# A change to a kernel

A Trainium2 kernel in raw Bass. Each change is traced through the code before it is run; then its result is given, and at the end why.

## The inputs

From the reference program:

~~~python
D_MODEL = 1024
BATCH = 1
SEQ = 1024
DEPTH = 1
DEC_BATCH = 8
DEC_SEQ = 16
PAST_LEN = 128
CHUNK = 64
EPS = 1e-6
NEG_INF = -1e30
GDN_HEADS = 4
GDN_DK = 128
GDN_DV = 128
GDN_CONV = 4
GDN_QK = GDN_HEADS * GDN_DK
GDN_V = GDN_HEADS * GDN_DV
GDN_CONV_CH = 2 * GDN_QK + GDN_V
SWA_HEADS = 4
SWA_KV_HEADS = 2
SWA_GROUP = SWA_HEADS // SWA_KV_HEADS
SWA_HD = 64
WINDOW = 128
WIN_CHUNKS = WINDOW // CHUNK
SWA_Q = SWA_HEADS * SWA_HD
SWA_KV = SWA_KV_HEADS * SWA_HD
SC_WIDTH = 256
SC_CONV = 3
MEM_TOKENS = 256
MEM_HEADS = 4
MEM_HD = D_MODEL // MEM_HEADS
D_FF = 2816
FFN_CONV = 3
IN_SIZES = (GDN_CONV_CH, GDN_V, GDN_HEADS, GDN_HEADS, SWA_Q, SWA_KV, SWA_KV, SC_WIDTH, SC_WIDTH, SC_WIDTH)
D_IN = GDN_CONV_CH + GDN_V + 2 * GDN_HEADS + SWA_Q + 2 * SWA_KV + 3 * SC_WIDTH
MIX_WIDTH = GDN_V + SWA_Q + SC_WIDTH
kernel_name = "hymba_gdn_swa_shortconv_streaming_step"
~~~

The reference program's inputs, by name, type and shape:

~~~text
x_prompt: float32 [1, 1024, 1024]
x_sample: float32 [8, 16, 1024]
mem_prompt: float32 [1, 256, 1024]
state_gdn: float32 [1, 8, 4, 128, 128]
state_gdn_conv: float32 [1, 8, 3, 1536]
cache_swa_k: float32 [1, 8, 128, 2, 64]
cache_swa_v: float32 [1, 8, 128, 2, 64]
state_sc_conv: float32 [1, 8, 2, 256]
cache_mem_k: float32 [1, 8, 256, 4, 256]
cache_mem_v: float32 [1, 8, 256, 4, 256]
state_ffn_conv: float32 [1, 8, 2, 5632]
norm_mix_g: float32 [1, 1024]
w_in: float32 [1, 1024, 3336]
w_gdn_conv: float32 [1, 4, 1536]
gdn_a_log: float32 [1, 4]
gdn_dt_bias: float32 [1, 4]
gdn_norm_g: float32 [1, 128]
swa_q_norm_g: float32 [1, 64]
swa_k_norm_g: float32 [1, 64]
swa_sinks: float32 [1, 4]
w_sc_conv: float32 [1, 3, 256]
w_o: float32 [1, 1024, 1024]
norm_mem_g: float32 [1, 1024]
mem_in_norm_g: float32 [1, 1024]
w_mq: float32 [1, 1024, 1024]
w_mk: float32 [1, 1024, 1024]
w_mv: float32 [1, 1024, 1024]
mem_q_norm_g: float32 [1, 256]
mem_k_norm_g: float32 [1, 256]
w_mo: float32 [1, 1024, 1024]
norm_ffn_g: float32 [1, 1024]
w_up: float32 [1, 1024, 5632]
w_ffn_conv: float32 [1, 3, 5632]
w_down: float32 [1, 2816, 1024]
~~~

## The kernel

This version passes the check below. Parts that the changes do not touch are left out, as marked.

~~~python
from contextlib import ExitStack
import concourse.bass as bass
from concourse import mybir
F32 = mybir.dt.float32
F32R = mybir.dt.float32r
ALU = mybir.AluOpType
ACT = mybir.ActivationFunctionType
AX = mybir.AxisListType
P = 128
D = 1024
KD = D // P
TP = 1024
NB, TB = 8, 16
TS = NB * TB
T = TP + TS
NT = T // P
PT = TP // P
NP = 3
TC = T // NP
PP = TP - 2 * TC
# ... lines 21 to 26 left out
FF = 2816
NF = FF // P
MEM = 256
SWA_HD = 64
V_MIX, V_MEM, V_MIN, V_FFN, V_MQ, V_GN, V_SQ, V_SK, V_GC, V_SC, V_FC = 0, 8, 16, 24, 32, 34, 35, 36, 37, 85, 91
# ... lines 32 to 34 left out
def xp_sample(buf, w, lo, n):
    s = TB + w - 1
    a = TP + w - 1
    return buf[:, a:a + NB * s].rearrange("p (b s) -> p b s", s=s)[:, :, lo:lo + n]
def seqs(ap):
    return ap.rearrange("p (b s) -> p b s", s=TB)
# ... lines 41 to 53 left out
    def sem(self, name):
        return self.stack.enter_context(self.nc.semaphore(name))
# ... lines 56 to 62 left out
    def sem(self, name):
        s = super().sem(name)
        self.sems.append(s)
        return s
# ... lines 67 to 83 left out
def setup(nc, C, A, ffn_old, ahead):
    with C.phase() as ph:
# ... lines 86 to 90 left out
        ffn_banks = ph.psum("ffn_old_t", [P, 2, 22, 16])
        loaded, ffn_landed, ready, turned, ffn_turned, copied = (ph.sem(f"s0_{n}") for n in (
# ... lines 93 to 127 left out
        def _(pool):
            step = stepper(pool, pool_step)
# ... lines 130 to 151 left out
def stepper(pool, sem):
    steps = 0
    def step(ins):
# ... lines 155 to 163 left out
    step(nc.gpsimd.affine_select(out=v, in_=one, compare_op=ALU.is_ge, fill=0.0, base=0,
                                 pattern=[[-s, P // s], [0, s]], channel_multiplier=1))
    step(nc.gpsimd.affine_select(out=v, in_=v, compare_op=ALU.is_ge, fill=0.0, base=s - 1,
                                 pattern=[[s, P // s], [0, s]], channel_multiplier=-1))
def masks(nc, C, blocks, pool, sem):
    step = stepper(pool, sem)
# ... lines 170 to 174 left out
        step(nc.gpsimd.affine_select(out=C.upto[:, kind, :], in_=blocks[:, k, :], compare_op=ALU.is_ge,
                                     fill=0.0, base=0, pattern=[[1, P]], channel_multiplier=-1))
        step(nc.gpsimd.affine_select(out=C.after[:, kind, :], in_=blocks[:, k, :], compare_op=ALU.is_gt,
                                     fill=0.0, base=0, pattern=[[-1, P]], channel_multiplier=1))
    for c in range(2):
        at = slice(64 * c, 64 * c + 64)
# ... lines 181 to 188 left out
def norm_turn(nc, C, tag, src, n_tiles, gain_col, out, out_lo=None, landed=(), ahead=None, with_masks=False,
              sums=None, split_first=None, room=None):
    with C.phase() as ph:
        group = 3 if n_tiles % 3 == 0 else n_tiles
        ng = n_tiles // group
        W = group * P
# ... lines 195 to 204 left out
        banks = ph.psum(f"{tag}_banks", [P, 4, 512])
        blocks = room[:, 7 * D:7 * D + 7 * P].rearrange("p (k c) -> p k c", k=7) if with_masks else None
        summed, rooted, inverted, scaled, turned, high, low = (
# ... lines 208 to 220 left out
        def _(act):
# ... lines 222 to 234 left out
            def turned_out(g):
                for k in range(KD):
                    i = g * KD + k
                    act.wait_ge(turned, i + 1)
                    nc.scalar.activation(out[:, k, g * W:g * W + W], banks[:, i % 4, 0:W], ACT.Copy,
                                         scale=C.vec[:, gain_col + k:gain_col + k + 1]).then_inc(high, 1)
# ... lines 241 to 246 left out
        def _(dve):
            def scale(g):
# ... lines 249 to 279 left out
class NormParts:
    GROUP, RING = 3, 4
    def __init__(self, nc, C, ph, tag, src, sums, gain_col, hi, lo, xn, banks):
        self.nc, self.C, self.src, self.sums, self.gain_col = nc, C, src, sums, gain_col
        self.hi, self.lo, self.banks = hi, lo, banks
        self.xn = xn.rearrange("p (i t d) -> p i t d", i=2, t=self.GROUP)
        self.root, self.inv = (ph.sb(f"{tag}_{n}", [P, NT]) for n in ("root", "inv"))
        self.rooted, self.inverted, self.scaled, self.turned, self.high, self.low = (
            ph.sem(f"{tag}_{n}") for n in ("rooted", "inverted", "scaled", "turned", "high", "low"))
# ... lines 289 to 295 left out
    def scale(self, dve, g):
# ... lines 297 to 315 left out
        k, cols, bank, gain = self.part(i)
# ... lines 317 to 319 left out
        k, cols, bank, gain = self.part(i)
# ... lines 321 to 343 left out
class FeatureWeights:
# ... lines 345 to 347 left out
        self.hi, self.lo = (C.sb(f"{tag}_w_{n}", [P, 2, KD, P], F32R, side="right") for n in ("hi", "lo"))
        self.landed = [C.sem(f"{tag}_w_landed{r}") for r in range(self.RING)]
        self.high, self.split = C.sem(f"{tag}_w_high"), C.sem(f"{tag}_w_split")
        self.dram = w_dram.rearrange("(k p) c -> p k c", p=P)
        self.columns = columns
    def load(self, sp, n):
        at = 0
# ... lines 355 to 390 left out
    tiles += [("conv", HEADS * j + h, [(512 * j + P * h, P)]) for j in (1, 0, 2) for h in range(HEADS)]
# ... lines 392 to 398 left out
GROUPS = ((PT, NT), (0, 4), (4, PT))
# ... lines 400 to 408 left out
class Blocks:
    def __init__(self, room):
# ... lines 411 to 414 left out
        self.xp = part(0, 2 * xp_len(4)).rearrange("p (a b) -> p a b", a=2)
        at = 2 * xp_len(4)
# ... lines 417 to 419 left out
        self.tail = part(at + 320, 54).rearrange("p (a b) -> p a b", a=2)
# ... lines 421 to 431 left out
def in_projection(nc, C, A, O, M, hi, lo, weights, spill, scratch):
# ... lines 433 to 435 left out
    at = {(kind, i): n for n, (kind, i, _) in enumerate(tiles)}
# ... lines 437 to 440 left out
    convs = [(n, i) for n, (kind, i, _) in enumerate(tiles) if kind == "conv"]
# ... lines 442 to 444 left out
    with C.phase() as ph:
        w_hi, w_lo, high, split = weights.hi, weights.lo, weights.high, weights.split
        R = M["blocks"]
        xp, y, old, tail, new_s, new_p = R.xp, R.y, R.old, R.tail, R.new_s, R.new_p
# ... lines 449 to 456 left out
        g, beta, up, tail_up, bu, gc = (M[n] for n in ("g", "beta", "up", "tail", "beta_up", "gc"))
        banks = ph.psum("proj_banks", [P, NP, 512])
# ... lines 459 to 526 left out
        def _(pe):
# ... lines 528 to 534 left out
            def turn_state(m):
                W = 3 if m < 2 else 4
# ... lines 537 to 589 left out
                    if n >= 1 and tiles[n - 1][0] == "conv":
                        turn_state(padded_of["conv", tiles[n - 1][1]])
# ... lines 592 to 622 left out
        def _(act):
# ... lines 624 to 673 left out
            def copy_v(e):
                act.wait_ge(v_turned, e + 1)
                for h in range(HEADS):
                    ins = nc.scalar.activation(kv[:, 4 + h, cols_of(e)], v_bank[:, h, :], ACT.Copy,
                                               scale=beta[:, tile_of(e), h:h + 1])
# ... lines 679 to 726 left out
                if n >= 1 and tiles[n - 1][0] == "conv":
# ... lines 728 to 733 left out
        def _(pool):
            def store_state(m):
                W = 3 if m < 2 else 4
# ... lines 737 to 751 left out
            for pad in range(14):
                W = 3 if pad < 2 else 4
# ... lines 754 to 784 left out
        def _(dve):
# ... lines 786 to 792 left out
            def taps(W, pad, vec0, stride):
                nonlocal steps
                L = xp_len(W) - (W - 1)
# ... lines 796 to 808 left out
            def gather_tail(m):
                W = 3 if m < 2 else 4
# ... lines 811 to 815 left out
            def save_state(m):
                W = 3 if m < 2 else 4
# ... lines 818 to 875 left out
            def eliminate(a, b):
                L, Y = square_of(R.tri), square_of(R.sol)
                for j in range(a, b):
# ... lines 879 to 881 left out
                    now = Y[:, 0:done, j + 1:B32]
                    stepped(nc.vector.tensor_tensor(now, now, part, ALU.subtract))
            def eliminate_sample():
                H = TB
                two_l, two_y = (buf.rearrange("p (b x) -> p b x", x=528)[:, :, 0:512].rearrange("p b (c r) -> p b c r", r=B32)
                                for buf in (R.tri, R.sol))
                for j in range(H - 1):
# ... lines 889 to 893 left out
                    now = two_y[:, :, 0:done, j + 1:H]
# ... lines 895 to 973 left out
def delta_scan(nc, C, A, O, M, spill, gc_by_head, ahead):
    q, kv, beta, tail, bu, dec = M["q"], M["kv"], M["beta"], M["tail"], M["beta_up"], M["gc_pairs"]
    R = M["blocks"]
    S_TILE = PT
    N = 2 * PT
    with C.phase() as ph:
        up = ph.sb("decay_up", [P, 3, HEADS, P])
# ... lines 981 to 988 left out
        S, Sg, u = (ph.sb(n, [P, HEADS, P]) for n in ("state", "state_decayed", "u"))
# ... lines 990 to 995 left out
        banks = [ph.psum(f"gdn_bank_{n}", [P, HEADS, P]) for n in range(8)]
# ... lines 997 to 1049 left out
        def _(pe):
# ... lines 1051 to 1115 left out
            def sample_o():
                for c in range(2):
                    now, other = rows_of(c)
# ... lines 1119 to 1139 left out
            def state_update(e, c):
                n = 2 * (e - 1) + c
                now, _ = rows_of(c)
# ... lines 1143 to 1149 left out
            def outputs(e, c):
                now, other = rows_of(c)
# ... lines 1152 to 1318 left out
        def _(pool):
            def masked(g):
                lo, hi = GROUPS[g]
# ... lines 1322 to 1334 left out
            def one_wq(b):
                slot = one[:, b % 2].rearrange("p h (a c) -> p h a c", a=2)
                c, now = b // 4, slice(TB * (b % 4), TB * (b % 4) + TB)
# ... lines 1338 to 1388 left out
        def _(dve):
# ... lines 1390 to 1417 left out
            def sample_u(c):
                now, _ = rows_of(c)
# ... lines 1420 to 1430 left out
            def new_u(e, c):
                n = 2 * (e - 1) + c
                now, _ = rows_of(c)
# ... lines 1434 to 1487 left out
def attention(nc, C, tag, scale, hide, sinks, scores, sample_scores, values, dest, loads=None, buffers=None,
# ... lines 1489 to 1491 left out
    with C.phase() as ph:
# ... lines 1493 to 1638 left out
        def _(act):
# ... lines 1640 to 1648 left out
            def exponentials(t):
# ... lines 1650 to 1655 left out
                for h in range(HEADS):
                    nc.scalar.activation(p[:, i, h, :], src[:, i, h, :], ACT.Exp, bias=nm[:, i, h:h + 1],
                                         scale=factor[:, t, h:h + 1] if factor is not None else 1.0 if hide else scale,
# ... lines 1659 to 1694 left out
        for to, name in ((self.k, "cache_swa_k"), (self.v, "cache_swa_v")):
            sp.dma_start(to[:], self.A[name][0].rearrange("b k h d -> k b (h d)")).then_inc(self.landed, 16)
PAIRS, PAIR_RING, RAW_RING = 2 * KD, 5, 4
# ... lines 1698 to 1702 left out
def window_and_memory(nc, C, A, O, M, ahead):
    sq, sk, sv = M["swa_q"], M["swa_k"], M["swa_v"]
    mem, mem_v, kT, kT_scratch = M["mem"], M["mem_v"], M["mem_k_t"], M["mem_k_scratch"]
    scale = float(SWA_HD) ** -0.5
    tile_at = [NT - 1] + list(range(NT - 1))
    last = NT - 1
    with C.phase() as ph:
# ... lines 1710 to 1722 left out
        w_hi, w_lo = (ph.sb(f"mkv_w_{n}", [P, PAIR_RING, 2, 512], F32R) for n in ("hi", "lo"))
        a_hi, a_lo = (ph.sb(f"mkv_act_{n}", [P, KD, MEM], F32R) for n in ("hi", "lo"))
# ... lines 1725 to 1757 left out
        def _(sp):
# ... lines 1759 to 1770 left out
            for j, (k, v) in enumerate((("p_swa_k", "p_swa_v"), ("s_swa_k", "s_swa_v"))):
                for name, at in ((k, k_rows[:, j, :]), (v, v_rows[:, PT - 1 + j, :])):
                    sp.dma_start(O[name][0].rearrange("b t h d -> (b t) (h d)"), at).then_inc(stored, 16)
# ... lines 1774 to 1786 left out
        def _(pe):
# ... lines 1788 to 1869 left out
            def output(i):
                t = tile_at[i]
                now = pT[:, i % 2]
# ... lines 1873 to 1928 left out
        def _(dve):
# ... lines 1930 to 1936 left out
            def low(f):
# ... lines 1938 to 1940 left out
                nc.vector.scalar_tensor_tensor(a_lo[:, f, :], bank[:, MEM * j:MEM * j + MEM], C.vec[:, V_MIN + f:V_MIN + f + 1],
                                               a_hi[:, f, :].bitcast(F32), ALU.mult, ALU.subtract).then_inc(m_low, 1)
            def weights_low(j):
                dve.wait_ge(w_high, j + 1)
                nc.vector.tensor_tensor(w_lo[:, j % PAIR_RING], raw[:, j % RAW_RING], w_hi[:, j % PAIR_RING].bitcast(F32),
                                        ALU.subtract).then_inc(split_dve, 1)
            def maxima(i):
# ... lines 1948 to 1961 left out
                nc.vector.tensor_tensor(es[:, b], C.sinks[:], mx[:, b], ALU.subtract).then_inc(max_step, 1)
                nc.vector.tensor_scalar(nm[:, b], mx[:, b], -1.0, None, ALU.mult).then_inc(max_step, 1)
            def denominators(i):
                b = i % 2
                dve.wait_ge(exp_done, EXPS * (i + 1))
                nc.vector.tensor_tensor(den[:, b], den[:, b], es[:, b], ALU.add).then_inc(den_step, 1)
# ... lines 1968 to 1975 left out
            def normalize_keys():
                dve.wait_ge(k_rooted, 1)
                nc.vector.tensor_scalar(k_mean[:], k_sums[:], 1.0 / 256, EPS, ALU.mult, ALU.add).then_inc(k_refined, 1)
# ... lines 1979 to 1982 left out
                nc.vector.scalar_tensor_tensor(k_inv[:], k_step[:], 1.5, k_inv[:], ALU.add, ALU.mult).then_inc(k_refined, 1)
# ... lines 1984 to 1988 left out
            def copy_keys(n):
                dve.wait_ge(k_turned, n + 1)
                nc.vector.tensor_tensor(kT[:, 2 * n:2 * n + 2, :], work[:, (2 + n) % 4].rearrange("p (a b) -> p a b", a=2),
                                        over(C.vec[:, V_MQ:V_MQ + 2], MEM), ALU.mult).then_inc(k_copied, 1)
# ... lines 1993 to 2033 left out
        def _(act):
            def root(r):
                act.wait_ge(summed, r + 1)
                nc.scalar.activation(logs[:, r, :].rearrange("p (n c) -> p n c", n=NP), row_bank(r)[:, :, 0:TC], ACT.Ln,
                                     scale=1.0 / SWA_HD, bias=C.eps[:, 0:1]).then_inc(logged, 1)
                act.wait_ge(logged, r + 1)
                nc.scalar.activation(logs[:, r, :], logs[:, r, :], ACT.Exp, scale=-0.5).then_inc(rooted, 1)
            def high(f):
# ... lines 2042 to 2046 left out
            def weights_high(j):
# ... lines 2048 to 2051 left out
                nc.scalar.activation(w_hi[:, j % PAIR_RING], raw[:, j % RAW_RING], ACT.Copy).then_inc(w_high, 1)
            def rows_out(g):
                m, c, t = g // 4, (g // 2) % 2, g % 2
                act.wait_ge(multiplied, KD * (g + 1))
                nc.scalar.activation(outs[m][:, t, 512 * c:512 * c + 512], m_flat, ACT.Copy).then_inc(m_copied, 1)
# ... lines 2057 to 2063 left out
            def copy_turned(i):
# ... lines 2065 to 2067 left out
                nc.scalar.activation(pT[:, i % 2], t_bank, ACT.Copy).then_inc(turned_copied, 1)
            def key_lengths():
# ... lines 2070 to 2077 left out
                nc.scalar.activation(k_logs[:], k_sums[:], ACT.Ln, scale=1.0 / 256, bias=C.eps[:, 0:1]).then_inc(k_logged, 1)
                act.wait_ge(k_logged, 1)
                nc.scalar.activation(k_inv[:], k_logs[:], ACT.Exp, scale=-0.5).then_inc(k_rooted, 1)
            nc.scalar.preload_act_table_set("natural_log_exp_and_others")
            act.wait_ge(v_turned, 1)
            nc.scalar.activation(v_rows[:, 0:8, :], t_bank, ACT.Copy).then_inc(v_copied, 1)
# ... lines 2084 to 2090 left out
            nc.scalar.activation(m_logs[:], m_sums[:], ACT.Ln, scale=1.0 / D, bias=C.eps[:, 0:1]).then_inc(m_logged, 1)
            act.wait_ge(m_logged, 1)
            nc.scalar.activation(m_inv[:], m_logs[:], ACT.Exp, scale=-0.5).then_inc(m_rooted, 1)
# ... lines 2094 to 2114 left out
        def _(pool):
            def weights_low(j):
                pool.wait_ge(w_high, j + 1)
                nc.gpsimd.tensor_tensor(w_lo[:, j % PAIR_RING], raw[:, j % RAW_RING], w_hi[:, j % PAIR_RING].bitcast(F32),
                                        ALU.subtract).then_inc(split_pool, 1)
# ... lines 2120 to 2140 left out
class RowWeights:
    RING = 3
    def __init__(self, C, tag, matrices, side="left"):
# ... lines 2144 to 2146 left out
    def at(self, i):
        return self.raw[:, i % self.RING, :]
    def load(self, sp, i):
        sp.dma_start(self.at(i), self.slices[i]).then_inc(self.landed[i % self.RING], 16)
# ... lines 2151 to 2159 left out
def row_projection(nc, C, tag, actT, n_tiles, weights, out, sums, residual=None, loaded=False, squares=None, stored=None,
                   stored_too=None):
    A_RING, together = 4, 3
    with C.phase() as ph:
        w_hi, w_lo = ph.sb(f"{tag}_w_hi", [P, KD, D], F32R), ph.sb(f"{tag}_w_lo", [P, KD, D], F32R)
        a_hi, a_lo = (ph.sb(f"{tag}_act_{n}", [P, A_RING, KD, P], F32R) for n in ("hi", "lo"))
        banks = ph.psum(f"{tag}_banks", [P, 8, 512])
# ... lines 2167 to 2186 left out
        def _(pe):
            def products(n, k):
                t, half = divmod(n, 2)
                col = slice(512 * half, 512 * half + 512)
# ... lines 2191 to 2210 left out
        def _(act):
            def act_hi_part(t):
                if t >= A_RING:
                    act.wait_ge(projected, 2 * (t - A_RING + 1))
                nc.scalar.activation(a_hi[:, t % A_RING], act_tile(t), ACT.Copy).then_inc(act_high, 1)
            act_hi_part(0)
            for k in range(KD):
                weights.wait(act, k)
                nc.scalar.activation(w_hi[:, k], weights.at(k), ACT.Copy).then_inc(w_high, 1)
# ... lines 2220 to 2245 left out
        def _(dve):
# ... lines 2247 to 2250 left out
            for n in range(2 * n_tiles):
# ... lines 2252 to 2256 left out
                nc.vector.tensor_tensor(to, to, banks[:, n % 8, :], ALU.add).then_inc(freed, 1)
def query_projection(nc, C, tag, src, src_sums, gain_col, hi, lo, weights, n_tiles, out, inv_norm, beside):
    RING = weights.RING
    with C.phase() as ph:
        w_hi, w_lo, high, split = weights.hi, weights.lo, weights.high, weights.split
        banks = ph.psum(f"{tag}_banks", [P, 2 * NP, 512])
        squares = ph.sb(f"{tag}_squares", [P, 2, T])
# ... lines 2264 to 2266 left out
        norm = NormParts(nc, C, ph, f"{tag}_norm", src, src_sums, gain_col, hi, lo,
                         out[:].rearrange("p k t -> p (k t)")[:, KD * T - 6 * D:KD * T],
# ... lines 2269 to 2283 left out
        def _(pe):
# ... lines 2285 to 2291 left out
            for n in range(n_tiles):
# ... lines 2293 to 2295 left out
                for p in range(NP):
                    for k in range(KD):
                        if n == 0:
                            norm.before_product(pe, p, k)
                        for i, (w, x) in enumerate(((w_hi, hi), (w_hi, lo), (w_lo, hi))):
                            ins = nc.tensor.matmul(banks[:, (n % 2) * NP + p, 0:TC], w[:, n % 2, k, :],
                                                   x[:, k, TC * p:TC * p + TC], start=(k == 0 and i == 0),
# ... lines 2303 to 2308 left out
        def _(act):
            def weights_high(n):
# ... lines 2311 to 2313 left out
                nc.scalar.activation(w_hi[:, n % 2], weights.raw[:, n % RING], ACT.Copy).then_inc(high, 1)
# ... lines 2315 to 2317 left out
            for n in range(n_tiles):
                for p in range(NP):
                    act.wait_ge(projected, NP * n + p + 1)
                    ins = nc.scalar.activation(out[:, n, TC * p:TC * p + TC], banks[:, (n % 2) * NP + p, 0:TC], ACT.Copy)
# ... lines 2322 to 2325 left out
            nc.scalar.activation(root[:], sums[:], ACT.Sqrt, scale=1.0 / 256, bias=C.eps[:, 0:1]).then_inc(rooted, 1)
# ... lines 2327 to 2337 left out
def memory_attention(nc, C, A, qT, inv_norm, kT, v, attnT):
# ... lines 2339 to 2378 left out
    def masks(pool, B, s, first, pT):
        for n in range(first, first + NB):
            slot, b = B["masked"][:, n % 2], n % NB
            if n >= 2:
# ... lines 2383 to 2388 left out
                nc.gpsimd.memset(slot[:, :, TB * was:TB * was + TB], 0.0)
            frm = qT[:, :, TP + TB * b:TP + TB * b + TB] if pT is None else pT[:, :, TB * b:TB * b + TB]
            nc.gpsimd.tensor_copy(slot[:, :, TB * b:TB * b + TB], frm).then_inc(B["masked_ready"], 1)
# ... lines 2392 to 2413 left out
    def sample_copies(dve, B, s, o_bank):
        for m in range(HEADS * NB):
# ... lines 2416 to 2418 left out
            nc.vector.tensor_tensor(B["kbT"][:, m % 2], o_bank[:, 4 * (m % 2):4 * (m % 2) + 4, :].rearrange(
                "p (j k) c -> p j (k c)", j=2), over(C.vec[:, V_MQ:V_MQ + 2], MEM), ALU.mult).then_inc(B["k_copied"], 1)
# ... lines 2421 to 2446 left out
class FfnWeights:
    def __init__(self, C, A):
        self.raw = C.sb("up_raw", [P, 2, KD, P])
        self.d_raw = C.sb("down_raw", [P, D])
        self.hi, self.lo = (C.sb(f"up_{n}", [P, 2, KD, P], F32R) for n in ("hi", "lo"))
        self.high, self.split = ([C.sem(f"f_{n}_{s}") for s in "gv"] for n in ("w_high", "split"))
# ... lines 2453 to 2455 left out
        self.d_landed = C.sem("f_d_landed")
    def load_up(self, sp, s, f):
        sp.dma_start(self.raw[:, s], self.w_up[:, :, bass.ds(P * f + FF * s, P)]).then_inc(self.w_landed[s], 16)
    def load_down(self, sp, f):
        sp.dma_start(self.d_raw[:], self.w_down[bass.ds(P * f, P), :]).then_inc(self.d_landed, 16)
    def high_first(self, nc, act, s):
        act.wait_ge(self.w_landed[s], 16)
        nc.scalar.activation(self.hi[:, s], self.raw[:, s], ACT.Copy).then_inc(self.high[s], 1)
    def low_first(self, nc, pool):
        for s in range(2):
            pool.wait_ge(self.high[s], 1)
            nc.gpsimd.tensor_tensor(self.lo[:, s], self.raw[:, s], self.hi[:, s].bitcast(F32), ALU.subtract
                                    ).then_inc(self.split[s], 1)
    def load_first(self, sp):
        self.load_up(sp, 0, 0)
        self.load_up(sp, 1, 0)
        self.load_down(sp, 0)
def ffn(nc, C, A, O, h, hi, lo, weights):
    W = 3
    L = xp_len(W)
    LY = L - (W - 1)
    NG = 2 * NT
    with C.phase() as ph:
        raw, d_raw, w_landed, d_landed = weights.raw, weights.d_raw, weights.w_landed, weights.d_landed
        w_hi, w_lo, w_high, split = weights.hi, weights.lo, weights.high, weights.split
        d_hi, d_lo = ph.sb("down_hi", [P, D], F32R), ph.sb("down_lo", [P, D], F32R)
        xp = ph.sb("ffn_conv_in", [P, 2, L])
        room = ph.sb("ffn_room", [P, 6 * D])
# ... lines 2484 to 2489 stand in the diff
        norm = NormParts(nc, C, ph, "nf", h, C.h_sums, V_FFN, hi, lo, room[:],
                         [banks[:, n, :] for n in (3, 4, 5, 7)])
        d_bank = (2, 6, 7, 0, 1)
        up, evacuated, padded, tailed, tap0, conv = (
            [ph.sem(f"f_{n}_{s}") for s in "gv"] for n in (
                "up", "evacuated", "padded", "tailed", "tap0", "conv"))
        d_split, d_high, silued, gated, a_high, a_ready, down, added, conv_step, zeroed = (
# ... lines 2497 to 2502 stand in the diff
            (xp[0:18, s], 2) for s in (G, V)]
        slot_of = [(b, j) for b, (_, n) in enumerate(row_slots) for j in range(n)][:2 * NF // 4]
        block = ph.block()
        def cycles(engine, body):
            body(0, True, 0, True)
            body(1, True, 1, True)
            with engine.Fori(2, NF - 1) as f:
                body(f, True, 2, True)
            body(NF - 1, True, 2, False)
            body(NF, False, 2, False)
        @block.sync
        def _(sp):
            weights.load_first(sp)
            sp.dma_start(old[:], C.ffn_old).then_inc(old_landed, 16)
            def body(f, now, before, more):
                if now and before:
                    for s in (G, V):
                        sp.wait_ge(split[s], f)
                        weights.load_up(sp, s, f)
                    sp.wait_ge(d_split, f)
                    weights.load_down(sp, f)
            cycles(sp, body)
            def store_y(t):
                sp.wait_ge(added, LAST + 2 * t + 2)
                to = O["y_prompt"][0, P * t:P * t + P, :] if t < PT else O["y_sample"].rearrange("b t d -> (b t) d")
                sp.dma_start(to, h[:, t, :]).then_inc(C.y_stored, 16)
            def store_rows(b):
                buf = row_slots[b][0]
                ms = [m for m, (at, _) in enumerate(slot_of) if at == b]
                c0, cn = 512 * ms[0], 512 * len(ms)
                sp.wait_ge(copied, ms[-1] + 1)
                sp.dma_start(O["p_ffn_conv"][0, 0][:, c0:c0 + cn], buf[0:2, 0:cn]).then_inc(C.ffn_rows_stored[0], 16)
                sp.dma_start(O["s_ffn_conv"][0].rearrange("b i c -> (b i) c")[:, c0:c0 + cn], buf[2:18, 0:cn]
# ... lines 2536 to 2544 left out
        def _(pe):
            def project(s, f, before):
                pe.wait_ge(split[s], f + 1)
                if before and s == V:
                    pe.wait_ge(evacuated[V], f)
                if s == G and before >= 2:
                    pe.wait_ge(added, NG * (f - 1) - 2)
                for p in range(NP):
                    n = 0
                    for k in range(KD):
                        if s == G and not before:
                            norm.before_product(pe, p, k)
                        for wt, x in ((w_hi, hi), (w_hi, lo), (w_lo, hi)):
                            ins = nc.tensor.matmul(banks[:, NP * s + p, 0:TC], wt[:, s, k, :], x[:, k, TC * p:TC * p + TC],
                                                   start=(n == 0), stop=(n == 3 * KD - 1))
                            n += 1
                    ins.then_inc(up[s], 1)
            def turn_rows(m):
                if m >= 3:
                    pe.wait_ge(copied, m - 2)
                for j in range(4):
                    s, i = divmod(4 * m + j, NF)
                    ins = nc.tensor.transpose(banks[0:18, NP + m % 3, P * j:P * j + P], tails[:, s, i, :], C.ident[:])
                ins.then_inc(turned, 1)
            def body(f, now, before, more):
                if now:
                    project(G, f, before)
                    project(V, f, before)
                else:
                    for s in (G, V):
                        pe.wait_ge(tailed[s], NF)
                    for m in range(3):
# ... lines 2577 to 2593 stand in the diff
            norm.first_third(pe)
            cycles(pe, body)
        @block.scalar
        def _(act):
            def weights_high(s, f, before):
                act.wait_ge(w_landed[s], 16 * (f + 1))
                if before:
                    act.wait_ge(up[s], NP * f)
                nc.scalar.activation(w_hi[:, s], raw[:, s], ACT.Copy).then_inc(w_high[s], 1)
            def evacuate(s, f, before):
                if before:
                    act.wait_ge(conv[s], f)
                    act.wait_ge(tailed[s], f)
                for p in range(NP):
                    act.wait_ge(up[s], NP * f + p + 1)
                    cn = TC if p < 2 else PP
                    nc.scalar.activation(xp[:, s, W - 1 + TC * p:W - 1 + TC * p + cn], banks[:, NP * s + p, 0:cn], ACT.Copy)
                nc.scalar.activation(xp_sample(xp[:, s, :], W, W - 1, TB), seqs(banks[:, NP * s + 2, PP:TC]), ACT.Copy
                                     ).then_inc(evacuated[s], 1)
            def first_tap(s, f, before):
                act.wait_ge(evacuated[s], f + 1)
                act.wait_ge(padded[s], f + 1)
                if before:
                    act.wait_ge(gated, f)
# ... lines 2618 to 2624 stand in the diff
                    weights_high(V, f, before)
                if before:
                    act.wait_ge(conv[G], f)
                    nc.scalar.activation(y[:, G, 0:LY], y[:, G, 0:LY], ACT.Silu).then_inc(silued, 1)
                    act.wait_ge(d_landed, 16 * f)
                    if before >= 2:
                        act.wait_ge(down, NG * (f - 1))
                    nc.scalar.activation(d_hi[:], d_raw[:], ACT.Copy).then_inc(d_high, 1)
                    act.wait_ge(gated, f)
                    nc.scalar.activation(a_hi[:], a[:], ACT.Copy).then_inc(a_high, 1)
                if now:
                    evacuate(G, f, before)
# ... lines 2637 to 2650 stand in the diff
                                     ).then_inc(copied, 1)
        @block.gpsimd
        def _(pool):
            weights.low_first(nc, pool)
            nc.gpsimd.memset(xp[:, :, 0:W - 1], 0.0).then_inc(zeroed, 1)
            pool.wait_ge(zeroed, 1)
            pool.wait_ge(old_landed, 16)
            def weights_low(s, f, before):
                pool.wait_ge(w_high[s], f + 1)
                nc.gpsimd.tensor_tensor(w_lo[:, s], raw[:, s], w_hi[:, s].bitcast(F32), ALU.subtract).then_inc(split[s], 1)
            def pads(s, f, before):
                if before:
                    pool.wait_ge(conv[s], f)
                nc.gpsimd.tensor_copy(xp_sample(xp[:, s, :], W, 0, W - 1),
                                      old[:, bass.ds(f + NF * s, 1), :].rearrange("p f (b i) -> p (f b) i", b=NB)).then_inc(padded[s], 1)
            def tail(s, f):
                pool.wait_ge(evacuated[s], f + 1)
                tile = bass.ds(f, 1)
# ... lines 2669 to 2675 stand in the diff
                    pool.wait_ge(d_high, f)
                    nc.gpsimd.tensor_tensor(d_lo[:], d_raw[:], d_hi[:].bitcast(F32), ALU.subtract).then_inc(d_split, 1)
                if now:
                    pads(G, f, before)
# ... lines 2680 to 2687 stand in the diff
            def taps(s, f):
                dve.wait_ge(tap0[s], f + 1)
                for j in (1, 2):
                    col = bass.ds(f + (V_FC + 2 * NF * j + NF * s), 1)
                    ins = nc.vector.scalar_tensor_tensor(y[:, s, 0:LY], xp[:, s, j:j + LY], C.vec[:, col],
                                                         y[:, s, 0:LY], ALU.mult, ALU.add)
                    if j == 1:
                        ins.then_inc(conv_step, 1)
# ... lines 2696 to 2702 stand in the diff
                    if before >= 2:
                        dve.wait_ge(a_ready, f - 1)
                        dve.wait_ge(a_high, f - 1)
                    nc.vector.tensor_tensor(a[:, 0:TP], y[:, G, 0:TP], y[:, V, 0:TP], ALU.mult)
                    nc.vector.tensor_tensor(seqs(a[:, TP:T]), xp_sample(y[:, G, :], W, 0, TB), xp_sample(y[:, V, :], W, 0, TB),
                                            ALU.mult).then_inc(gated, 1)
                    dve.wait_ge(a_high, f)
                    nc.vector.tensor_tensor(a_lo[:], a[:], a_hi[:].bitcast(F32), ALU.subtract).then_inc(a_ready, 1)
                if now:
                    taps(G, f)
                if before:
                    for n in range(NG):
                        t, half = divmod(n, 2)
                        to = h[:, t, 512 * half:512 * half + 512]
# ... lines 2717 to 2723 stand in the diff
    with ExitStack() as stack:
        C = Ctx(nc, stack)
        C.ident, C.ones, C.pair_ones = (C.sb(n, [P, P]) for n in ("ident", "ones", "pair_ones"))
        C.vec, C.k_gain = C.sb("vec", [P, V_ALL]), C.sb("k_gain", [P, 256])
        C.seq_mask = C.sb("seq_mask", [P, NB])
        C.h_sums = C.sb("h_sums", [P, NT])
        C.a_log, C.dt_bias, C.sinks, C.eps = (C.sb(n, [P, 4]) for n in ("a_log", "dt_bias", "sinks", "eps"))
        C.state_stored, C.window_stored, C.memory_stored, C.y_stored = (
            C.sem(f"{n}_stored") for n in ("state", "window", "memory", "y"))
        C.conv_stored, C.ffn_rows_stored = ([C.sem(f"{n}_stored{i}") for i in range(2)] for n in ("conv", "ffn_rows"))
        C.sc_landed, C.keys_stored = C.sem("sc_landed"), C.sem("keys_stored")
        C.spilled, C.spill_landed = [C.sem(f"spilled{i}") for i in range(2)], C.sem("spill_landed")
        x_tiles = [A["x_prompt"][0, P * t:P * t + P, :] for t in range(PT)] + [
            A["x_sample"].rearrange("b t d -> (b t) d")]
        C.ffn_old = nc.dram_tensor("ffn_old_kept", (P, 2 * NF, 16), F32, kind="Internal").ap()
        C.ffn_old_stored = C.sem("ffn_old_stored")
        columns = [cols for _, _, cols in column_tiles()]
        spill = nc.dram_tensor("spill", (len(SPILL), P, T), F32, kind="Internal").ap()
        gc_scratch = (nc.dram_tensor("gc_by_head", (HEADS, T), F32, kind="Internal").ap(),
                      nc.dram_tensor("gc_by_chunk", (2, NT * HEADS, 64), F32, kind="Internal").ap())
        mix = ExitStack()
        with ExitStack() as first:
            M = {}
            mix_phase = mix.enter_context(C.phase())
            C.mixT = mix_phase.sb("mixT", [P, KD, T], side="right")
            M["q"], M["gate"] = C.mixT[:, 0:4], C.mixT[0:8, 7]
            M["gc_pairs"] = C.mixT[:, 6:8].rearrange("p a b -> p (a b)").rearrange("p (t h c) -> p t h c", t=NT, h=HEADS)
            for name, shape in (("upto", [P, 2, P]), ("after", [P, 2, P]), ("block_mask", [P, P]), ("upto_pairs", [P, 2, 64]),
                                ("hide", [P, 3, 256])):
                M[name] = first.enter_context(nc.sbuf_tensor(name, shape, F32))
# ... lines 2754 to 2756 left out
            M["ffn_old"] = keys_values.enter_context(nc.sbuf_tensor("ffn_old", [P, 2 * NF, 16], F32))
            M["kv"] = keys_values.enter_context(nc.sbuf_tensor("kv", [P, 8, T], F32))
            delta = keys_values.enter_context(ExitStack())
            for name in ("g", "beta", "up", "tail", "beta_up", "gc"):
                M[name] = delta.enter_context(nc.sbuf_tensor(f"gate_{name}", [P, NT, HEADS], F32))
            M["blocks"] = Blocks(delta.enter_context(nc.sbuf_tensor("room", [P, ROOM], F32)))
            x_rows = M["kv"][:].rearrange("p a b -> p (a b)").rearrange("p (t d) -> p t d", d=D)
            with C.phase() as ph:
# ... lines 2765 to 2772 left out
                xn_hi, xn_lo = (ph.sb(f"x_{n}", [P, KD, T], F32R) for n in ("hi", "lo"))
                norm_turn(nc, C, "nx", x_rows, NT, V_MIX, xn_hi, xn_lo, landed=x_landed, with_masks=True,
                          room=C.mixT[:].rearrange("p k t -> p (k t)"),
# ... lines 2776 to 2783 left out
            M["mem_k_scratch"] = nc.dram_tensor("mem_k_t_kept", (P, KD, MEM), F32, kind="Internal").ap()
            swa = first.enter_context(nc.sbuf_tensor("swa_rows", [P, 4, T], F32, side="right"))[:]
# ... lines 2786 to 2802 left out
        with ExitStack() as second:
            kT = second.enter_context(nc.sbuf_tensor("mem_k_t", [P, KD, MEM], F32))
            v = second.enter_context(nc.sbuf_tensor("mem_v", [P, 2, D], F32))
            with C.phase() as ph:
                hn_hi, hn_lo = (ph.sb(f"hn_{n}", [P, KD, T], F32R, side="right") for n in ("hi", "lo"))
# ... lines 2808 to 2813 left out
                qT = second.enter_context(nc.sbuf_tensor("mem_q_t", [P, KD, T], F32))
                inv_norm = second.enter_context(nc.sbuf_tensor("mem_q_inv_norm", [P, NT, HEADS], F32))
                query_projection(nc, C, "mq", h, C.h_sums, V_MEM, hn_hi, hn_lo, weights, KD, qT, inv_norm, load_memory)
            attnT = attn.enter_context(nc.sbuf_tensor("mem_attn_t", [P, KD, T], F32, side="right"))
# ... lines 2818 to 2821 left out
        hi, lo = (C.sb(f"h_{n}", [P, KD, T], F32R) for n in ("hi", "lo"))
        weights = FfnWeights(C, A)
        ffn(nc, C, A, O, h, hi, lo, weights)
# ... lines 2825 to 2851 left out
~~~

## The check

Each version is built for the chip and then run in the instruction-level simulator with its race detector on. The run must end, and the outputs must be finite and agree with the reference within bounds. A version can fail by a data race, a semaphore race, a deadlock, NaN or inf, wrong values, a read of memory that it has not written, or a refusal by the build. The simulator fills memory that was never written with NaN and refuses most reads of bytes that still belong to an earlier tile.

## Change 1, to the kernel above

~~~diff
--- before.py
+++ after.py
@@ -2484,6 +2484,9 @@
         y = room[:, 0:2 * (LY + 2)].rearrange("p (s c) -> p s c", s=2)
         a = ph.sb("ffn_gated", [P, T])
         a_hi, a_lo = ph.sb("gated_hi", [P, T], F32R), ph.sb("gated_lo", [P, T], F32R)
+        end_d_hi, end_d_lo = (w[:, 0].rearrange("p k c -> p (k c)") for w in (w_hi, w_lo))
+        end_hi, end_lo = hi[:, 0], lo[:, 0]
+        end_taps = room[:, 2 * (LY + 2):2 * (LY + 2) + 2 * LY].rearrange("p (j c) -> p j c", j=2)
         old, old_landed = ph.sb("ffn_old_back", [P, 2 * NF, 16]), ph.sem("f_old_landed")
         tails = ph.sb("ffn_tails", [P, 2, NF, 18])
         banks = ph.psum("ffn_banks", [P, 8, 512])
@@ -2497,6 +2500,10 @@
             ph.sem(f"f_{n}") for n in ("d_split", "d_high", "silued", "gated", "a_high", "a_ready", "down",
                                        "added", "conv_step", "zeroed"))
         turned, copied = ph.sem("f_turned"), ph.sem("f_copied")
+        end_evacuated, end_tapped, end_step, end_gated, end_high, end_ready = (ph.sem(f"f_end_{n}") for n in (
+            "evacuated", "tapped", "step", "gated", "high", "ready"))
+        def end_cols(p):
+            return slice(p * TC, p * TC + TC if p < 2 else LY)
         G, V = 0, 1
         LAST = NG * (NF - 1)
         row_slots = [(raw[0:18].rearrange("p s k c -> p (s k c)"), 4)] + [(y[0:18, s], 2) for s in (G, V)] + [
@@ -2577,17 +2584,21 @@
                         turn_rows(m)
                 if before:
                     pe.wait_ge(evacuated[G], f + 1 if now else NF)
-                    pe.wait_ge(a_ready, f)
+                    if now:
+                        pe.wait_ge(a_ready, f)
                     pe.wait_ge(d_split, f)
+                    x_hi, x_lo, m_hi, m_lo = (a_hi, a_lo, d_hi, d_lo) if now else (end_hi, end_lo, end_d_hi, end_d_lo)
                     for n in range(NG):
                         t, half = divmod(n, 2)
-                        bank = banks[:, d_bank[n % 5], :]
+                        bank = banks[:, d_bank[(n if now else n + NG) % 5], :]
+                        if not now and n % 6 == 0:
+                            pe.wait_ge(end_ready, n // 6 + 1)
                         if n >= 5 or before >= 2:
                             pe.wait_ge(added, NG * (f - 1) + n - 4)
                         tok, col = slice(P * t, P * t + P), slice(512 * half, 512 * half + 512)
-                        nc.tensor.matmul(bank, a_hi[:, tok], d_hi[:, col], start=True, stop=False)
-                        nc.tensor.matmul(bank, a_hi[:, tok], d_lo[:, col], start=False, stop=False)
-                        nc.tensor.matmul(bank, a_lo[:, tok], d_hi[:, col], start=False, stop=True
+                        nc.tensor.matmul(bank, x_hi[:, tok], m_hi[:, col], start=True, stop=False)
+                        nc.tensor.matmul(bank, x_hi[:, tok], m_lo[:, col], start=False, stop=False)
+                        nc.tensor.matmul(bank, x_lo[:, tok], m_hi[:, col], start=False, stop=True
                                          ).then_inc(down, 1)
                         if not now and n % 2 and n < NG - 1:
                             turn_rows(3 + n // 2)
@@ -2618,7 +2629,42 @@
                 col = bass.ds(f + (V_FC + NF * s), 1)
                 nc.scalar.activation(y[:, s, 0:LY], xp[:, s, 0:LY], ACT.Copy, scale=C.vec[:, col]
                                      ).then_inc(tap0[s], 1)
+            def last_tile():
+                f = NF - 1
+                act.wait_ge(d_landed, 16 * NF)
+                act.wait_ge(up[G], NP * NF)
+                nc.scalar.activation(end_d_hi[:], d_raw[:], ACT.Copy).then_inc(d_high, 1)
+                act.wait_ge(conv[G], NF)
+                nc.scalar.activation(y[:, G, 0:LY], y[:, G, 0:LY], ACT.Silu).then_inc(silued, 1)
+                act.wait_ge(conv[V], f)
+                act.wait_ge(tailed[V], f)
+                act.wait_ge(padded[V], NF)
+                act.wait_ge(gated, f)
+                for p in range(NP):
+                    act.wait_ge(up[V], NP * f + p + 1)
+                    cn = TC if p < 2 else PP
+                    ins = nc.scalar.activation(xp[:, V, W - 1 + TC * p:W - 1 + TC * p + cn], banks[:, NP * V + p, 0:cn], ACT.Copy)
+                    if p == 2:
+                        ins.then_inc(end_evacuated, 1)
+                        ins = nc.scalar.activation(xp_sample(xp[:, V, :], W, W - 1, TB), seqs(banks[:, NP * V + 2, PP:TC]), ACT.Copy)
+                        ins.then_inc(evacuated[V], 1)
+                        act.wait_ge(evacuated[V], NF)
+                    else:
+                        ins.then_inc(end_evacuated, 1)
+                    act.wait_ge(end_evacuated, p + 1)
+                    at = end_cols(p)
+                    for j in range(W):
+                        to = y[:, V, at] if j == 0 else end_taps[:, j - 1, at]
+                        col = V_FC + 2 * NF * j + NF * V + f
+                        ins = nc.scalar.activation(to, xp[:, V, at.start + j:at.stop + j], ACT.Copy, scale=C.vec[:, col:col + 1])
+                    ins.then_inc(end_tapped, 1)
+                for p in range(NP):
+                    act.wait_ge(end_gated, p + 1)
+                    at = slice(p * TC, p * TC + TC)
+                    nc.scalar.activation(end_hi[:, at], a[:, at], ACT.Copy).then_inc(end_high, 1)
             def body(f, now, before, more):
+                if not now:
+                    return
                 if before:
                     first_tap(V, f - 1, before >= 2)
                 if now and before:
@@ -2637,14 +2683,16 @@
                     first_tap(G, f, before)
                     if more:
                         weights_high(G, f + 1, True)
-                    evacuate(V, f, before)
+                        evacuate(V, f, before)
+                    else:
+                        last_tile()
             norm.factors()
             weights.high_first(nc, act, 0)
             norm.on_scalar(act, lambda: weights.high_first(nc, act, 1))
             cycles(act, body)
             for s in (G, V):
                 act.wait_ge(split[s], NF)
-                act.wait_ge(conv[s], NF)
+            act.wait_ge(end_ready, NP)
             for m, (b, j) in enumerate(slot_of):
                 act.wait_ge(turned, m + 1)
                 nc.scalar.activation(row_slots[b][0][:, 512 * j:512 * j + 512], banks[0:18, NP + m % 3, :], ACT.Copy
@@ -2669,7 +2717,34 @@
                 nc.gpsimd.tensor_copy(tails[:, s, tile, 0:2], xp[:, s, TP:TP + 2].unsqueeze(1))
                 nc.gpsimd.tensor_copy(tails[:, s, tile, 2:18].rearrange("p f (b i) -> p (f b) i", b=NB),
                                       xp_sample(xp[:, s, :], W, TB, 2)).then_inc(tailed[s], 1)
+            def last_tile():
+                f = NF - 1
+                pool.wait_ge(d_high, NF)
+                nc.gpsimd.tensor_tensor(end_d_lo[:], d_raw[:], end_d_hi[:].bitcast(F32), ALU.subtract).then_inc(d_split, 1)
+                pads(V, f, True)
+                pool.wait_ge(silued, NF)
+                pool.wait_ge(a_ready, f)
+                for p in range(NP):
+                    at = end_cols(p)
+                    pool.wait_ge(end_tapped, p + 1)
+                    if p == 2:
+                        tail(V, f)
+                    for j in range(W - 1):
+                        nc.gpsimd.tensor_tensor(y[:, V, at], y[:, V, at], end_taps[:, j, at], ALU.add).then_inc(end_step, 1)
+                        pool.wait_ge(end_step, (W - 1) * p + j + 1)
+                    now = slice(p * TC, p * TC + (TC if p < 2 else PP))
+                    ins = nc.gpsimd.tensor_tensor(a[:, now], y[:, G, now], y[:, V, now], ALU.mult)
+                    if p == 2:
+                        ins = nc.gpsimd.tensor_tensor(seqs(a[:, TP:T]), xp_sample(y[:, G, :], W, 0, TB),
+                                                      xp_sample(y[:, V, :], W, 0, TB), ALU.mult)
+                    ins.then_inc(end_gated, 1)
+                for p in range(NP):
+                    at = slice(p * TC, p * TC + TC)
+                    pool.wait_ge(end_high, p + 1)
+                    nc.gpsimd.tensor_tensor(end_lo[:, at], a[:, at], end_hi[:, at].bitcast(F32), ALU.subtract).then_inc(end_ready, 1)
             def body(f, now, before, more):
+                if not now:
+                    return
                 if now and before:
                     weights_low(V, f, before)
                 if before:
@@ -2680,8 +2755,10 @@
                     tail(G, f)
                     if more:
                         weights_low(G, f + 1, True)
-                    pads(V, f, before)
-                    tail(V, f)
+                        pads(V, f, before)
+                        tail(V, f)
+                    else:
+                        last_tile()
             cycles(pool, body)
         @block.vector
         def _(dve):
@@ -2696,7 +2773,7 @@
                         dve.wait_ge(conv_step, 2 * f + s + 1)
                 ins.then_inc(conv[s], 1)
             def body(f, now, before, more):
-                if before:
+                if before and now:
                     taps(V, f - 1)
                     dve.wait_ge(conv[V], f)
                     dve.wait_ge(silued, f)
@@ -2717,7 +2794,7 @@
                         dve.wait_ge(down, NG * (f - 1) + n + 1)
                         if before >= 2:
                             dve.wait_ge(added, NG * (f - 2) + n + 1)
-                        nc.vector.tensor_tensor(to, to, banks[:, d_bank[n % 5], :], ALU.add).then_inc(added, 1)
+                        nc.vector.tensor_tensor(to, to, banks[:, d_bank[(n if now else n + NG) % 5], :], ALU.add).then_inc(added, 1)
             norm.on_vector(dve)
             cycles(dve, body)
 def program(nc, A, O):
~~~

### Trace

1. The hunks.
- H1: new views. `end_d_hi/lo` are the G slot of `w_hi/w_lo`, 1024 columns. `end_hi/lo` are `hi[:, 0]`, `lo[:, 0]`. `end_taps` lies in `room` after `y`.
- H2: six `end_*` semaphores and `end_cols`.
- H3 (PE): cycle f=22 uses the `end_*` operands, waits `end_ready` instead of `a_ready`, and shifts the banks by NG.
- H4 (ACT): `last_tile`; the cycle-22 body is removed.
- H5 (ACT): `evacuate(V)` moves under `more`; the final `conv[s]` waits become `end_ready >= 3`.
- H6, H7 (Pool): `last_tile`; the cycle-22 body is removed; `pads(V)` and `tail(V)` move under `more`.
- H8, H9 (DVE): gating is skipped at f=22; banks shift.

2. Numbers. NF=22, NG=18, T=1152, TC=384, PP=256, LAST=378. `xp_len` is left out; `xp_sample` implies L=1026+8·18=1170, LY=1168. `y` ends at column 2340 and `end_taps` at 2340+2336=4676, inside 6144. `end_cols` gives 0:384, 384:768, 768:1168. Tap reads reach 1168+2=1170=L. No SBUF or PSUM is added.

3. ACT writes `end_d_hi` over `w_hi[:, G]`. Is the last G projection finished? `act.wait_ge(up[G], NP * NF)` asks 66, posted by the last matmul of project(G,21). The Trainium skill, "TensorE: Matmul & The Clock Gate", states that matmuls start and end in program order. Pool's read of `w_hi[:, G]` in `weights_low(G,21)` posted split[G]=22, which that projection waited for. `d_landed` 16·22=352 is met by `load_first` plus 21 loads. Pool writes `end_d_lo` after `d_high >= 22`, which follows up[G]=66. PE waits `d_split >= 22` before using both. Each link is a semaphore.

4. Counts.
- silued: 21 from bodies 1..21, plus `last_tile` = 22.
- conv[G]: 22. conv[V]: 21, and every remaining wait asks 21.
- padded[V], tailed[V], evacuated[V]: 21 plus one = 22.
- gated, a_high, a_ready: 21.
- end_evacuated, end_tapped, end_gated, end_high, end_ready: 3 each. end_step: 6, waited as 2p+j+1.

All waits are reachable by count.

5. Is there a cycle? Pool's `last_tile` needs d_high=22, which ACT posts first, needing only `d_landed` and `up[G]`. ACT then needs conv[G]=22 from DVE `taps(G,21)`, which precedes DVE's add loop. It also needs padded[V]=22, which Pool posts directly after `end_d_lo`. PE at f=22 waits tailed[V]=22, posted by Pool at p=2 after end_tapped=3. ACT needs up[V]=66, issued before PE's down loop of f=21. ACT's final copies wait end_ready=3, and neither Pool nor ACT's `last_tile` waits on `copied` or on cycle-22 PE work. The graph has no loop.

6. The V convolution by parts. At p=0 ACT writes `xp` columns 2:386, waits end_evacuated=1, and reads 0:386. At p=1 it writes 386:770 and reads 384:770. At p=2 it writes 770:1026 plus the sample slots, waits evacuated[V]=22 and end_evacuated=3, and reads 768:1170, with the pads covered by padded[V]=22. The weight column `V_FC + 2*NF*j + NF*V + f` matches `first_tap` (j=0) and `taps` (j=1,2). The overwrite of `xp[:, V]` follows conv[V]=21 and tailed[V]=21; the overwrite of `y[:, V]` follows gated=21. Does one `end_tapped` increment cover three activations? The Trainium skill, "PSUM — Partial Sum Buffer", calls the ScalarE queue strict FIFO and says attached increments fire on completion. The increment sits on the last of the three writers, which touch disjoint buffers. `end_taps` is written before Pool reads it, and norm's use of `room` ended before project(G,0). PE's cycle-21 down loop uses banks 2,6,7,0,1 while ACT reads 3,4,5.

7. Pool arithmetic. All operands are in SBUF. Each add is followed by an `end_step` wait, so the next read of `y[:, V]` is guarded. `y[:, G]` is read after silued=22. Writing `a` follows a_ready=21, which itself followed a_high=21, so both readers of the old `a` are done. At p=2 two multiplies write 768:1024 and 1024:1152, with `end_gated` on the second. The Trainium skill, "GPSIMD Engine Reference", warns that consecutive Pool instructions are no barrier between cores. Here both use the same partitions per core, a core takes the next instruction after finishing its share, and completion needs all eight.

8. ACT writes `end_hi` over `hi[:, 0]`, which project(V,21) reads. The copies come after the whole first loop, which waited up[V]=63+2+1=66. Pool writes `end_lo` over `lo[:, 0]` after `end_high`, inheriting that order. PE at n=0, 6, 12 waits end_ready 1, 2, 3 for tiles 0–2, 3–5, 6–8, columns 0:384, 384:768, 768:1152. Parts and tiles agree.

9. Banks at f=22. PE and DVE both use `d_bank[(n+18)%5]`. Cycle 21 ended on indices 3,4,0,1,2 for n=13..17. The wait is added ≥ 378+n−4. At n=0: index 3, needs 374, the add of n=13 in cycle 21 (360+14), index 3. At n=1: 375, n=14, index 4. At n=4: 378, n=17, index 2. At n=5: 379, the own n=0. At n=17: 391, n=12, both index 0. The removed `a_ready >= 22` wait used to order these reuses; the shift makes the ring waits exact instead. `turn_rows` writes banks 3–5 after tailed[V]=22, which follows evacuated[V]=22, the last of ACT's reads there.

10. Row slots. ACT's final copies overwrite `raw`, `y[0:18]` and `xp[0:18]`. slot_of has 11 entries: raw 4, y G 2, y V 2, xp G 2, xp V 1. `raw` follows split=22. `y` was last read by Pool's multiplies, before end_gated=3, which ACT waited for. `xp[:, V]` was read by `tail(V)`, which precedes `turned` through PE's tailed wait, and by ACT's own taps, which reach ACT through end_tapped, end_gated. `xp[:, G]` follows conv[G]=22. A slot of 1024 columns fits the 1170 of each row and stays clear of `end_taps`.

11. Removed blocks. DVE at f=22 keeps `down` ≥ 378+n+1 and `added` ≥ 360+n+1. ACT's removed `down` wait guarded `d_hi`, and DVE's waits guarded `a_lo`; neither is written after cycle 21. Pool's read of `d_raw` for tile 20 precedes load 21 by SP's `d_split >= 21`. `pads(V,21)` keeps its conv[V]=21 wait. Semaphore increments come from one engine each, except none shared: d_high, silued on ACT, d_split on Pool.

12. Legality. `last_tile` runs in `body(NF - 1, ...)`, outside `Fori`, so its indices are static. ACT Copy into float32r matches `d_hi`. Pool subtract into float32r writes `end_lo`, read as a matmul operand like `d_lo`. `w[:, 0]` is contiguous over k and c, so the merge is valid. Many of the semaphore names are left out; whether six more fit cannot be totalled.

13. Weighing. No fault was found on the printed lines. The riskiest new access is the cycle-22 matmul into a bank still being added from cycle 21, closed by `d_bank[(n if now else n + NG) % 5]` together with `pe.wait_ge(added, NG * (f - 1) + n - 4)`. Next comes the overwrite of `hi[:, 0]`, closed by up[V]=66. The residual risk is the detector's treatment of single increments covering several writers. The forecast is a pass.

Verdict before the run: it passes the check (chance of passing: 80 in 100).

### Result

The version passed the check. It also gave the right result on a Trainium2 chip.

## Why change 1 passed

A near version failed with a data race:

~~~text
PsumBankConflict: PSUM bank conflict (core 0): DVE READ(ffn_banks) and the earlier PE WRITE(ffn_banks) both use PSUM bank 2, partitions 0-31, and nothing orders them: the earlier instruction is PE instruction #9719 and engine DVE is only synchronized with PE instructions through #9700.
Prior Instruction I-11668 :  PE Matmult wait:S[f_added]>=374 out=[dt.float32@ffn_banks_set+1024:[[4096, 128], [1, 512]]] in=[dt.float32r@up_hi_set:[[2048, 128], [1, 512]], dt.float32r@h_hi_set:[[9216, 128], [1, 128]]] start_tensor_calc=True stop_tensor_calc=False tile_size=(128, 128) tile_position=(0, 0) 
[cut]
~~~

From that version to this one:

~~~diff
--- before.py
+++ after.py
@@ -2591,5 +2591,5 @@
                     for n in range(NG):
                         t, half = divmod(n, 2)
-                        bank = banks[:, d_bank[n % 5], :]
+                        bank = banks[:, d_bank[(n if now else n + NG) % 5], :]
                         if not now and n % 6 == 0:
                             pe.wait_ge(end_ready, n // 6 + 1)
@@ -2795,5 +2795,5 @@
                         if before >= 2:
                             dve.wait_ge(added, NG * (f - 2) + n + 1)
-                        nc.vector.tensor_tensor(to, to, banks[:, d_bank[n % 5], :], ALU.add).then_inc(added, 1)
+                        nc.vector.tensor_tensor(to, to, banks[:, d_bank[(n if now else n + NG) % 5], :], ALU.add).then_inc(added, 1)
             norm.on_vector(dve)
             cycles(dve, body)
~~~

The weakest place is PE's down loop in the last cycle, f=22. The change puts `pe.wait_ge(a_ready, f)` under `if now`. In cycles with `now`, that wait still orders bank reuse, because DVE posts `a_ready` after all adds of the previous cycle. At f=22 only `pe.wait_ge(added, NG * (f - 1) + n - 4)` remains, and it is exact only if the five-bank ring continues across cycles; NG=18 is not a multiple of 5 (rule from the code).

With `n % 5`, n=0 writes `d_bank[0]`, bank 2, after added>=374. DVE's adds n=14..17 of cycle 21 may still be pending, and n=15 reads bank 2. The message matches: a start matmul with `wait:S[f_added]>=374` on `up_hi` and `h_hi`, against a DVE read of bank 2, which is that n=15 add: it is the only add on bank 2 among n=14..17, and the add of n=0 in cycle 22 waits for `down`. The 19 PE instructions after #9700 up to #9719 also fit: six matmuls of n=16 and n=17, twelve transposes of three `turn_rows`, and this matmul.

With `d_bank[(n if now else n + NG) % 5]`, n=0 takes index 3, bank 0, last read by add n=13, count 360+14=374. DVE's hunk keeps the reader on the same bank. Two engines on one bank and quadrant at the same time raise a collision error and can corrupt data; no chip run of the near version is shown.

The trace in hindsight. The forecast was right. Step 9 decided it: it matched each `added` value to the last reader of the shifted bank, and 374 at n=0 is the wait in the near version's message. One clause of step 6 is false: norm's work does not end before project(G,0), because `norm.before_product(pe, p, k)` is called inside it. The conclusion holds, since `end_taps` is first written in cycle 21. Step 11 is incomplete: DVE's removed waits `a_ready >= f - 1` and `a_high >= f - 1` guarded the overwrite of `a`, which Pool does write in `last_tile`; step 7 covers that write. Step 2 inferred L=1170 from `xp_sample` with `xp_len` left out, and the `NormParts` lines that fix norm's last use of `room` are left out as well. The pass settles the two open doubts for the check: six more semaphores build (step 12), and the detector accepts single increments covering several writers (step 13).

To carry over. When a change removes a coarse wait from one cycle of a matmul loop over a ring of PSUM banks, check that the remaining counted wait names the last reader of the very bank being rewritten. If that wait counts back by the ring size and the trip count is not a multiple of it, carry the bank index over from the previous cycle on both writer and reader, or raise the count to that of the last reader.
